# A change to a kernel

A Trainium2 kernel in raw Bass. Each change is traced through the code before it is run; then its result is given, and at the end why.

## The inputs

From the reference program:

~~~python
D_MODEL = 1024
BATCH = 1
SEQ = 256
DEPTH = 2
N_A_LAYERS = DEPTH // 2
N_B_LAYERS = DEPTH - N_A_LAYERS
HEAD_DIM = 64
RWKV_HEADS = D_MODEL // HEAD_DIM
DECAY_LORA = 64
AAA_LORA = 64
GATE_LORA = 160
ATTN_HEADS = D_MODEL // HEAD_DIM
KV_HEADS = 4
GROUP = ATTN_HEADS // KV_HEADS
WINDOW = 128
BLOCK = 128
D_FF = 2816
CONV_WIDTH = 3
RMS_EPS = 1e-6
GN_EPS = 64e-5
NEG_INF = -1e30
N_MIXERS = 2
CHUNK = 128
GMLP_WIDTH = 2 * D_MODEL
GMLP_GROUPS = 8
GMLP_GROUP_DIM = GMLP_WIDTH // GMLP_GROUPS
FOX_HEAD_DIM = 64
FOX_HEADS = D_MODEL // FOX_HEAD_DIM
FOX_WIDTH = FOX_HEADS * FOX_HEAD_DIM
Q_BLOCK = 128
D_FF_2 = 4 * D_MODEL
N_GMLP = (DEPTH + 1) // 2
N_FOX = DEPTH // 2
LN_EPS = 1e-5
_drawn_inputs = setup_inputs
def setup_inputs(seed=0):
    out = dict(first_inputs(seed))
    for name, value in second_inputs(seed + 1).items():
        if name != "x":
            out[name + "_2"] = value
    return out
def setup_inputs(seed=0):
    import zlib
    import numpy as np
    out = dict(_drawn_inputs(seed))
    spreads = {}
    factors = {'w_decay1': 8.0,
     'w_decay2': 8.0,
     'sinks': 5.565,
     'conv_b': 3.408,
     'gmlp_ln_g_2': 8.0,
     'gmlp_ln_b_2': 8.0,
     'fox_q_g_2': 30.947,
     'fox_k_g_2': 33.54,
     'mix_norm_g_2': 5.824,
     'mlp_norm_g_2': 3.805}
    for name, (base, spread) in spreads.items():
        noise = np.random.default_rng([zlib.crc32(name.encode()), seed]).standard_normal(out[name].shape)
        drawn = base * np.exp(spread * noise) if base else spread * noise
        out[name] = __import__('jax').numpy.asarray(drawn.astype(out[name].dtype))
    for name, factor in factors.items():
        out[name] = (out[name] * factor).astype(out[name].dtype)
    return out
~~~

## The kernel

This version passes the check below. Parts that the changes do not touch are left out, as marked.

~~~python
from contextlib import ExitStack
import concourse.bass as bass
from concourse import mybir
ACT = mybir.ActivationFunctionType
ALU = mybir.AluOpType
F32 = mybir.dt.float32
F32R = mybir.dt.float32r
AXX = mybir.AxisListType.X
P = 128
T = 256
NT = T // P
D = 1024
NF = D // P
# ... lines 14 to 16 left out
NP1 = FF1 // 256
NP2 = 4096 // 256
NPG = 2048 // 256
KAPPA = 0.6065306597126334
RMS_EPS, GN_EPS, LN_EPS = 1e-6, 64e-5, 1e-5
RAW, RING = 6, 3
# ... lines 23 to 29 left out
W_Q, W_KZ, W_KD, W_V = 2048, 4096, 6144, 7168
AT_S, AT_PT, AT_ST = 12288, 13440, 14208
# ... lines 32 to 37 stand in the diff
    def u(w, c):
        return ("U", w, c)
# ... lines 40 to 42 left out
        at[name] = len(slots)
# ... lines 44 to 97 left out
def build(nc, A, out):
    slots, at = weight_stream(A)
    special = [n for n, s in enumerate(slots) if s[0] in ("L1A", "L1G", "L2", "G2", "KEPT")]
    def unit0(n):
        return 2 * (n - sum(s < n for s in special))
    unit_slot = [(n, j) for n in range(len(slots)) if n not in special for j in range(2)]
    stages = core_stages()
    stage_no = {s: k for k, s in enumerate(stages)}
    with ExitStack() as ctx:
# ... lines 107 to 113 left out
        uhi = sb("uhi", [P, RING, 1024], F32R)
        ulo = sb("ulo", [P, RING, 1024], F32R)
        xn_hi = sb("xn_hi", [P, NF, T], F32R)
# ... lines 117 to 123 stand in the diff
        ones = sb("ones", [P, P])
        bones = sb("bones", [P, P])
# ... lines 126 to 133 left out
        ps = ctx.enter_context(nc.psum_tensor("ps", [P, 4096], F32))
        def S(off, n=2048):
            return sc_[:, off:off + n]
        def bank(b, n=512, off=0):
            return ps[:, 512 * b + off:512 * b + off + n]
        def acc(tok, half=None, base=0):
# ... lines 140 to 244 left out
        lo_done = sem("lo_done")
        unit_done = sem("unit_done")
# ... lines 247 to 255 left out
        x_ready = sem("x_ready")
# ... lines 257 to 270 left out
        xhi_done = sem("xhi_done")
        xlo_done = sem("xlo_done")
# ... lines 273 to 309 left out
        y_done = sem("y_done")
# ... lines 311 to 315 left out
        prod_done = sem("prod_done")
# ... lines 317 to 324 left out
        att_on = sem("att_on")
# ... lines 326 to 340 left out
        vln_done = sem("vln_done")
# ... lines 342 to 344 left out
        xsum_done = sem("xsum_done")
# ... lines 346 to 361 left out
        dve_step = sem("dve_step")
# ... lines 363 to 377 left out
        def raw_unit(n, j):
            r = raw[:, n % RAW, :]
            if n in O_EARLY:
                r = S((S_X, S_MB)[O_EARLY.index(n)])
            if kind(n) == "D":
# ... lines 383 to 393 stand in the diff
        def split_hi(act, m, i=None):
            if m >= len(unit_slot):
                return
            n, j = slot_of(m)
            k, u = (0, 0) if i is None else (16 * i, 12 * i)
            if n in O_EARLY:
# ... lines 400 to 407 stand in the diff
                return
            n, j = slot_of(m)
            u = 0 if i is None else 12 * i
# ... lines 411 to 419 stand in the diff
            return m0 + units[1]
        def mm(o, l, r, start, stop):
            return nc.tensor.matmul(o, l, r, start=start, stop=stop, skip_group_check=True)
        def u_unit(pe, m, o, mhi, mlo, i=None):
# ... lines 424 to 437 stand in the diff
                mm(outs[0], w[0][0][:, k, :], mhi[:, k, :], k == 0, False)
                mm(outs[0], w[0][1][:, k, :], mhi[:, k, :], False, False)
# ... lines 440 to 448 stand in the diff
                        pe.wait_ge(lo_split, n0 + k + 1)
                    last = mm(outs[j], w[j][0][:, k, :], mlo[:, k, :], False, k == NF - 1)
                last.then_inc(unit_done, 1)
# ... lines 452 to 458 stand in the diff
                t = slice(P * tok, P * tok + P)
                for half in range(2):
                    c = slice(512 * half, 512 * half + 512)
                    mm(acc(tok, half, base), lhi[:, t], wh[:, c], first, False)
                    mm(acc(tok, half, base), lhi[:, t], wl[:, c], False, False)
                if n0 is None:
                    for half in range(2):
                        c = slice(512 * half, 512 * half + 512)
                        last = mm(acc(tok, half, base), llo[:, t], wh[:, c], False, final)
            if n0 is not None:
                pe.wait_ge(xlo_done, n0)
                for tok in range(NT):
                    t = slice(P * tok, P * tok + P)
                    for half in range(2):
                        c = slice(512 * half, 512 * half + 512)
                        last = mm(acc(tok, half, base), llo[:, t], wh[:, c], False, final)
            return last.then_inc(unit_done, 1)
        XS_PIECES = [(0, 0), (0, 2), (1, 0), (1, 1), (1, 2)]
# ... lines 477 to 483 stand in the diff
            for half in range(2):
                for j in range(2):
                    if half == 0:
                        pe.wait_ge(lo_done, m + j + 1)
# ... lines 488 to 491 left out
            last.then_inc(unit_done, 1)
            for half in range(2):
                if half and beside is not None:
                    beside()
                products(1, 1, half, True).then_inc((half_ps, unit_done)[half], 1)
        def d_gemm(pe, name, lhi, llo, nk=NF, base=0, before=None, by_token=False, n0=None, beside=None):
            m0 = unit0(at[name])
            for k in range(nk - 2 if by_token else nk):
                if before is not None:
                    before(k)
                d_unit(pe, m0 + k, lhi[:, k, :], llo[:, k, :], k == 0, k == nk - 1, base=base,
                       n0=None if n0 is None else n0 + k + 1)
            if by_token:
                if before is not None:
                    before(nk - 2)
                d_last_pair(pe, m0 + nk - 2, lhi[:, nk - 2:nk, :], llo[:, nk - 2:nk, :], base, beside)
        block = ctx.enter_context(nc.Block())
        @block.sync
        def _(sp):
            for n in range(NT):
                sp.dma_start(x_sb[:, n, :], A["x"][0][P * n:P * n + P, :]).then_inc(x_in[n], 16)
            def load(n, i=None):
# ... lines 514 to 516 left out
                if n >= RAW:
                    o = n - RAW
                    if o in special:
                        sp.wait_ge(*[(lora_ps, 2), (lora2_ps, 4), (lora_ps, 4), (gate_ps, 2), (y_done, 4),
# ... lines 521 to 523 left out
                    else:
                        sp.wait_ge(lo_done, (0 if i is None else 12 * i) + unit0(o) + 2)
# ... lines 526 to 605 left out
        def _(pool):
# ... lines 607 to 652 left out
            blocks = gb[:, 0, 0:512].rearrange("p (k t) -> p k t", t=P)
# ... lines 654 to 683 left out
            pool.wait_ge(x_ready, 1)
# ... lines 685 to 698 left out
            pool.wait_ge(x_ready, 3)
            pool.dma_start(S(G_W, 1024).rearrange("p (g s) -> p g s", s=P),
# ... lines 701 to 706 stand in the diff
            pool.dma_start(S(F_WF, 128).rearrange("p (k h) -> p k h", h=H),
# ... lines 708 to 733 left out
        def _(pe):
            def gated_transposes(tok, b):
                for f in range(4):
# ... lines 737 to 746 stand in the diff
                        pe.wait_ge(x_part, 2 * n - 1 + b)
                    if n and tok == 1 and b == 2:
                        pe.wait_ge(x_ready, n)
                    for f in range(2):
                        c = (2 * b + f) * P
                        last = nc.tensor.transpose(turned(n, 2 * b + f)[:, P * tok:P * tok + P],
                                                   (x_sb if n else xs)[:, tok, c:c + P], ident[:, :])
# ... lines 754 to 761 stand in the diff
                for tok in range(NT):
                    last = nc.tensor.transpose(bank(3 + TURNED[n], P, P * tok), xscale(tok).to_broadcast([P, P]), ident[:, :])
                last.then_inc(spread_ps, 1)
            def proj(name, q0, mhi, mlo, pairs=4, n0=None, hi_split=xhi_done, lo_split=xlo_done, between=None,
                     last=None):
                m0 = unit0(at[name])
                for q in range(pairs):
# ... lines 769 to 774 left out
                    outs = [bank((4 if q0 < 18 else 0) + (q0 + q) % 4, T, T * j) for j in range(2)]
# ... lines 776 to 995 left out
            for st in stages[6:]:
                core(*st)
                if st == ("u", 3, 0):
                    for b in range(2):
                        pe.wait_ge(y_done, 1 + b)
# ... lines 1001 to 1004 left out
            for tok in range(NT):
                t = slice(P * tok, P * tok + P)
                if tok == 1:
                    for b in range(2):
                        pe.wait_ge(y_done, 3 + b)
                        gated_transposes(1, b)
                for j in range(5):
                    if j % 4 == 0:
                        pe.wait_ge(xlo_done, 4 * tok + (4 if j else 2))
                    if tok == 0:
                        pe.wait_ge(lo_done, m + j + 1)
                    wh, wl = ring_of(m + j)
# ... lines 1017 to 1023 left out
                    if tok == 1:
                        last.then_inc(unit_done, 1)
            d_unit(pe, m + 5, xn_hi[:, 5, :], xn_lo[:, 5, :], False, False, base=4)
            d_last_pair(pe, m + NF - 2, xn_hi[:, NF - 2:NF, :], xn_lo[:, NF - 2:NF, :], 4)
            def conv_ffn(l, split):
                m0, HP0 = unit0(at[f"ffn{l}"]), l * NP1
                def up(p, i=None):
                    k = 0 if i is None else 2 * i
                    m = m0 if p == 0 else m0 + 4 + 6 * (p - 1) if p < NP1 - 1 else m0 + 6 * NP1 - 10
                    for part in range(2):
                        if p >= 2:
# ... lines 1035 to 1041 stand in the diff
                            if p == 0 and j == 0:
                                spread_scale(1 + 2 * l)
# ... lines 1044 to 1069 left out
            conv_ffn(0, 8)
            norm(2)
# ... lines 1072 to 1078 stand in the diff
                    for tok in range(NT):
                        t, o = slice(P * tok, P * tok + P), bank(tok)
                        mm(o, xm_hi[:, k, t], wh[:, j, :], k == 0, False)
                        mm(o, xm_hi[:, k, t], wl[:, j, :], False, False)
                for j in range(2):
                    k = 2 * e + j
                    pe.wait_ge(xlo_done, 8 * 2 + k + 1)
                    for tok in range(NT):
                        last = mm(bank(tok), xm_lo[:, k, P * tok:P * tok + P], wh[:, j, :], False, k == NF - 1)
                last.then_inc(unit_done, 1)
            def swa_keys():
                spread_scale(2)
                pe.wait_ge(kdup_done, 2)
                pe.wait_ge(xlo_done, 8 * 4)
# ... lines 1093 to 1101 left out
            def attention(a, name, q, k, v):
                N0 = 16 * a
                def half_transposes(s, tok):
                    pe.wait_ge(att_on, 4 * a + 2 * s + 2)
# ... lines 1106 to 1142 left out
                def before(k):
# ... lines 1144 to 1148 left out
                d_gemm(pe, name, xn_hi, xn_lo, base=4, before=before, by_token=True,
                       beside=(lambda: norm_tok(7, 0)) if a else None)
# ... lines 1151 to 1158 left out
            norm(4)
            m = unit0(at["gv"])
            for h in range(2):
# ... lines 1162 to 1168 stand in the diff
            pe.wait_ge(aux_in, 16 * 5)
            pe.wait_ge(gv_done, 2)
            for g in range(NPG):
# ... lines 1172 to 1174 left out
            mu_, md, HP0 = unit0(at["gu"]), unit0(at["gd"]), 2 * NP1
            vg = S(G_V, 4096).rearrange("p (n c) -> p n c", c=2048)
            wst = S(G_W, 1024).rearrange("p (g t) -> p g t", t=P)
            def gate_up(p):
                if p == 2:
                    pe.wait_ge(ws_done, 1)
                if p >= 4:
                    pe.wait_ge(scaled_done, 4 * NP1 + p - 3)
                for j in range(2):
                    u_unit(pe, mu_ + 2 * p + j, bank(p % 4, T, T * j), xn_hi, xn_lo)
            def spatial(p):
                if p == 0:
                    pe.wait_ge(vln_done, 2)
                if p >= 4:
                    pe.wait_ge(prod_done, HP0 + p - 3)
# ... lines 1190 to 1195 left out
            def gate_down(q):
                pe.wait_ge(hlo_done, HP0 + q + 1)
                if q == 0:
                    pe.wait_ge(scaled_done, 4 * NP1 + NPG)
# ... lines 1200 to 1216 left out
            def mlp(l, split):
                m0, HP0 = unit0(at[f"mlp{l}"]), 2 * NP1 + NPG + l * NP2
                def up(p, i=None):
                    if p >= 3:
                        pe.wait_ge(act_done, (0 if i is None else 3 * i) + HP0 + p - 2)
# ... lines 1222 to 1228 stand in the diff
                def down(q, i=None):
# ... lines 1230 to 1248 left out
                up(NP2 - 2)
# ... lines 1250 to 1258 stand in the diff
                wf = S(F_WP, 128).rearrange("p (k h) -> p k h", h=H)
                o = bank(0, T)[0:H, :]
                for k in range(NF):
                    last = mm(o, wf[:, k, :], f3(S(F_V))[:, k, :], k == 0, k == NF - 1)
                last.then_inc(flog_ps, 1)
            def head_transposes(which, b0):
                pe.wait_ge(fn_done, 2 * which + 2)
                for b in range(4):
                    for f in range(2):
                        for tok in range(NT):
                            c = (2 * b + f) * P
                            last = nc.tensor.transpose(bank(b0 + b, P, T * f + P * tok), xs[:, tok, c:c + P],
# ... lines 1271 to 1279 stand in the diff
                    head_transposes(0, 4)
            def before_fg(k):
                if k == 5:
                    head_transposes(1, 0)
            d_gemm(pe, "fk", xn_hi, xn_lo, base=4, before=before_fk, n0=8 * 7)
            pe.wait_ge(flog_sc, 1)
            pe.wait_ge(spread_done, 5)
            d_gemm(pe, "fq", xn_hi, xn_lo, before=before_fq)
            pe.wait_ge(fz_done, 8)
            d_gemm(pe, "fg", xn_hi, xn_lo, base=4, before=before_fg)
            pe.wait_ge(fz_done, 16)
            d_gemm(pe, "fv", xn_hi, xn_lo)
            pe.wait_ge(fgate_done, 2)
            pe.wait_ge(cum_in, 32)
# ... lines 1294 to 1300 stand in the diff
            nxt = [0]
            def upto(m):
                while nxt[0] < m:
                    split_hi(act, nxt[0])
                    nxt[0] += 1
# ... lines 1306 to 1317 left out
            def rms(n, tok):
                A_(xs[:, tok, :], x_sb[:, tok, :], ACT.Square, accum_out=stat[:, tok:tok + 1]).then_inc(sq_done, 1)
                act.wait_ge(sq_done, NT * n + tok + 1)
                A_(stat[:, 2 + tok:3 + tok], stat[:, tok:tok + 1], ACT.Sqrt, bias=epsc[:, 0:1], scale=1.0 / D)\
                    .then_inc(rms_done, 1)
            def x_squares(n, tok):
                if tok:
                    act.wait_ge(x_ready, n)
# ... lines 1326 to 1328 left out
            def x_roots(n):
                act.wait_ge(xsq_done, NT * n)
# ... lines 1331 to 1334 left out
            def out_root(k, tok):
                act.wait_ge(hsq_done, 4 * k + 2 * tok + 2)
                act.wait_ge(heps_done, NT * k + tok + 1)
                A_(stat[:, 10 + tok:11 + tok], stat[:, 30 + tok:31 + tok], ACT.Sqrt, bias=stat[:, 28 + tok:29 + tok])\
                    .then_inc(hrms_done, 1)
            def boundary(n, nxt_units, k=None, base=0):
                if k is not None:
# ... lines 1342 to 1347 left out
                    act.wait_ge(unit_done, nxt_units)
# ... lines 1349 to 1351 left out
            def split_x(s, e, g, dst=xn_hi):
                for b in range(4):
                    act.wait_ge(tr_done, 4 * e + b + 1)
                    if s == 3:
                        act.wait_ge(xlo_done, 8 * 2 + 2 * b + 2)
                    for f in range(2):
                        sc = 1.0 if g is None else col(g + 2 * b + f)
                        A_(dst[:, 2 * b + f, :], turned(e - (e > 1), 2 * b + f), ACT.Copy, scale=sc).then_inc(xhi_done, 1)
            def proj(name, dst, pairs=4, scale=1.0, func=ACT.Copy, between=None, squares=None,
                     square_cols=None, after=None):
                m0 = unit0(at[name])
                for q in range(pairs):
                    upto(m0 + 2 * q + 5)
                    act.wait_ge(unit_done, m0 + 2 * q + 2)
# ... lines 1366 to 1378 left out
                    if after is not None and q in after:
# ... lines 1380 to 1386 stand in the diff
                act.wait_ge(x_in[tok], 16)
# ... lines 1388 to 1394 left out
            for f in range(NF):
# ... lines 1396 to 1398 left out
                A_(xn_hi[:, f, :], f3(S(S_W))[:, f, :], ACT.Copy).then_inc(rhi_done, 1)
# ... lines 1400 to 1432 left out
            def gates():
                act.wait_ge(lo_done, unit0(at["kept"] - RAW) + 2)
# ... lines 1435 to 1447 left out
            act.wait_ge(unit_done, 24)
            act.wait_ge(lo_done, unit0(at["kept"] + 1 - RAW) + 2)
# ... lines 1450 to 1519 left out
            def conv_ffn(l):
# ... lines 1521 to 1538 left out
                def hid_hi(q, i=None):
                    k, u = (0, 0) if i is None else (2 * i, 12 * i)
                    act.wait_ge(prod_done, k + HP0 + q + 1)
                    if (q >= 2 or i is not None) and q < NP1 - 1:
                        act.wait_ge(unit_done, u + m0 + 6 * q - 2)
                    A_(hid(xm_hi, ffn_buf(q)), S(C_H, 512).rearrange("p (f t) -> p f t", t=T), ACT.Copy)\
                        .then_inc(hhi_done, 1)
# ... lines 1546 to 1558 stand in the diff
                    whole(3, i)
                whole(8)
                for q, ends in FFN_TAIL:
# ... lines 1562 to 1578 left out
            act.wait_ge(unit_done, m + 4)
# ... lines 1580 to 1596 left out
            def attention(a, name, fox):
                N0, m0 = 16 * a, unit0(at[name])
                st = S(AT_ST, 160).rearrange("p (h k) -> p h k", k=10)
                def half_hi(s):
                    for b in range(2):
                        act.wait_ge(att_ot, 4 * a + 2 * s + b + 1)
                        f = 4 * s + 2 * b
                        A_(xn_hi[:, f:f + 2, :], f3(bank(2 * s + b)), ACT.Copy).then_inc(att_ohi, 1)
# ... lines 1605 to 1632 left out
            for h in range(2):
                upto(m + 8 * h + 11)
                act.wait_ge(unit_done, m + 8 * h + 8)
# ... lines 1636 to 1638 left out
            mu_, md, HP0 = unit0(at["gu"]), unit0(at["gd"]), 2 * NP1
# ... lines 1640 to 1648 left out
            def gate_act(q):
                upto(mu_ + 2 * q + (5 if q < NPG - 1 else 4))
                act.wait_ge(scaled_done, 4 * NP1 + q + 1)
# ... lines 1652 to 1654 left out
            def gate_hi(q):
                act.wait_ge(prod_done, HP0 + q + 1)
                if q >= 3:
                    act.wait_ge(unit_done, md + 2 * q - 4)
                A_(hid(xm_hi, q % 3), S(C_H, 512).rearrange("p (f t) -> p f t", t=T), ACT.Copy).then_inc(hhi_done, 1)
            gate_hi(0)
            gate_act(NPG - 1)
            warm(ACT.Sqrt)
# ... lines 1663 to 1669 stand in the diff
                m0, HP0 = unit0(at[f"mlp{l}"]), 2 * NP1 + NPG + l * NP2
                def relu(q, i=None):
                    m = m0 + 2 if q == 0 else m0 + 4 * q - (2 if q == NP2 - 1 else 0)
                    act.wait_ge(unit_done, (0 if i is None else 12 * i) + m)
                    if q >= 1 or i is not None:
                        act.wait_ge(prod_done, (0 if i is None else 3 * i) + HP0 + q)
                    A_(S(C_A, 512), bank(4 * l + q % 3), ACT.Relu).then_inc(act_done, 1)
                def hid_hi(q, i=None):
                    act.wait_ge(prod_done, (0 if i is None else 3 * i) + HP0 + q + 1)
                    if q >= 3 or i is not None:
                        act.wait_ge(unit_done, (0 if i is None else 12 * i) + m0 + 4 * q - 6)
                    A_(hid(xm_hi, q % 3), S(C_H, 512).rearrange("p (f t) -> p f t", t=T), ACT.Copy)\
                        .then_inc(hhi_done, 1)
                def whole(p, i=None):
# ... lines 1684 to 1692 stand in the diff
                for q, units in MLP_TAIL:
                    relu(q)
                    hid_hi(q)
                    nxt[0] = split_all(split_hi, act, m0, units)
# ... lines 1697 to 1705 left out
            mk, mq, mg, mv, mo = (unit0(at[n]) for n in ("fk", "fq", "fg", "fv", "fo"))
            def head_squares(m, base):
                act.wait_ge(unit_done, m + 8)
                act.wait_ge(xscale_done, 6)
                for tok in range(NT):
                    A_(S(F_V + D * tok, D), acc(tok, base=base), ACT.Square, scale=xscale(tok)).then_inc(fsq_done, 1)
# ... lines 1712 to 1746 left out
            act.wait_ge(unit_done, mg + 8)
# ... lines 1748 to 1751 left out
            act.wait_ge(unit_done, mv + 8)
            act.wait_ge(fss_done, 4)
            A_(S(F_V, D), acc(0), ACT.Copy, scale=xscale(0)).then_inc(v_done, 1)
# ... lines 1755 to 1762 left out
        def _(dve):
            nxt = [0]
            def upto(m):
                while nxt[0] < m:
                    split_lo(dve, nxt[0])
                    nxt[0] += 1
# ... lines 1769 to 1794 left out
            def scale_squared(n):
                dve.wait_ge(xsq_done, NT * n)
# ... lines 1797 to 1804 left out
            def split_x(s, g, hi=xn_hi, lo=xn_lo):
                for b in range(4):
                    dve.wait_ge(xhi_done, 8 * s + 2 * b + 2)
                    for f in range(2):
                        src, h, l = turned(s - (s > 2), 2 * b + f), hi[:, 2 * b + f, :].bitcast(F32), lo[:, 2 * b + f, :]
                        if g is None:
                            TT(l, src, h, ALU.subtract).then_inc(xlo_done, 1)
                        else:
                            STT(l, src, col(g + 2 * b + f), h, ALU.mult, ALU.subtract).then_inc(xlo_done, 1)
            def out_norm(n, nxt_units, k, row, loads, base=0):
                dve.wait_ge(gb_in[row], 16 * loads)
                for tok in range(NT):
# ... lines 1817 to 1825 left out
                    dve.wait_ge(hrms_done, NT * k + tok + 1)
                    step(nc.vector.reciprocal(stat[:, 12 + tok:13 + tok], stat[:, 10 + tok:11 + tok]))
                    for c, done in (((slice(0, D), x_tok),),
# ... lines 1829 to 1831 left out
                        STT(x_sb[:, tok, c], xs[:, tok, c], stat[:, 12 + tok:13 + tok], x_sb[:, tok, c],
                            ALU.mult, ALU.add).then_inc(done, 1)
            def add_out(n, nxt_units, base=0, times=False):
                for tok, s, v, c, done in ((0, half_ps, 3 * n - 1, slice(0, D), x_tok), (1, half_ps, 3 * n, slice(0, 256), x_part),
# ... lines 1836 to 1838 left out
                    if times:
                        ins = STT(x_sb[:, tok, c], acc(tok, base=base)[:, c], xscale(tok), x_sb[:, tok, c], ALU.mult, ALU.add)
                    else:
                        ins = TT(x_sb[:, tok, c], x_sb[:, tok, c], acc(tok, base=base)[:, c], ALU.add)
                    ins.then_inc(done, 1)
# ... lines 1844 to 1850 stand in the diff
            for j, k in enumerate((1, 4)):
                c = slice(64 * j, 64 * j + 64)
                mu = vec[:, V_MU + 8 * k:V_MU + 8 * k + 8].unsqueeze(2).to_broadcast([P, NF, HD])
# ... lines 1854 to 1916 left out
            TT(S(S_MA).rearrange("p (k t) -> p k t", t=HD), G4,
               sm[:, 48:80].unsqueeze(2).to_broadcast([P, 4 * NF, HD]), ALU.subtract).then_inc(dd_done, 1)
# ... lines 1919 to 2012 left out
            def beside(stage):
# ... lines 2014 to 2049 left out
            for k, (name, i, g) in enumerate(stages):
# ... lines 2051 to 2077 left out
                if name in ("sb", "sk"):
# ... lines 2079 to 2092 left out
                    if name == "sb":
                        dve.wait_ge(adt_done, 2 * (2 * i + g) + 1)
                        TT(core_buf(g, "Y0"), core_buf(g, "Ad"), eye(8), ALU.add).then_inc(adt_done, 1)
                    beside((name, i, g))
                    continue
                if name == "rs":
                    r = core_u(i // 2)[:, i % 2, 4 * g:4 * g + 4, :]
                    TT(r, r, by_head(o[0][:, 0:256]), ALU.add).then_inc(moved[ring_bank[k][0]], 1)
# ... lines 2101 to 2128 left out
            def conv_ffn(l):
                m0, HP0 = unit0(at[f"ffn{l}"]), l * NP1
                c_ = [S(C_A, 512).rearrange("p (f t) -> p f t", t=T), S(C_B, 512).rearrange("p (f t) -> p f t", t=T)]
                def taps(q, i=None):
                    u, k, c = (0, 0, 0) if i is None else (12 * i, 2 * i, 4 * i)
                    m = m0 + 4 if q == 0 else m0 + 8 + 6 * (q - 1) if q < NP1 - 1 else m0 + 6 * (NP1 - 1)
                    dve.wait_ge(unit_done, u + m)
# ... lines 2136 to 2148 left out
                def prod(q, i=None):
# ... lines 2150 to 2152 left out
                    for t in range(2):
                        last = STT(S(C_H + T * t, T), c_[1][:, t, :],
                                   vec[:, bass.ds(V_CB + 44 * l + 22 + 2 * q + t + c, 1)], S(C_G + T * t, T),
                                   ALU.add, ALU.mult)
                    last.then_inc(prod_done, 1)
# ... lines 2158 to 2170 stand in the diff
                    whole(2, i)
                    whole(3, i)
                whole(8)
                for q, ends in FFN_TAIL:
# ... lines 2175 to 2198 left out
            for q in range(4):
                upto(min(m + 2 * q + 5, m + 10))
                dve.wait_ge(unit_done, m + 2 * q + 2)
# ... lines 2202 to 2204 left out
            def attention(a, name, fox):
# ... lines 2206 to 2215 left out
                def scaled(s, n):
# ... lines 2217 to 2221 left out
                    else:
                        last.then_inc(att_on, 1)
                def gated(s, n):
                    if fox:
                        cs = slice(512 * s, 512 * s + 512)
                        gate = S(F_G).rearrange("p (n c) -> p n c", c=D)
                        TT(xs[:, n, cs], xs[:, n, cs], gate[:, n, cs], ALU.mult).then_inc(att_on, 1)
# ... lines 2229 to 2300 left out
            mu_, md, HP0 = unit0(at["gu"]), unit0(at["gd"]), 2 * NP1
            vg = S(G_V, 4096).rearrange("p (n c) -> p n c", c=2048)
            def gate_scale(q):
                upto(mu_ + 2 * q + (5 if q < NPG - 1 else 4))
                dve.wait_ge(unit_done, mu_ + 2 * q + 2)
# ... lines 2306 to 2311 left out
            for q in range(NPG - 1):
# ... lines 2313 to 2316 left out
                if 1 <= q < 3:
                    dve.wait_ge(gc_done, q)
                    STT(vg[:, q - 1, :], vg[:, q - 1, :], stat[:, 25 + q:26 + q], S(G_LB, 2048), ALU.mult, ALU.add)\
                        .then_inc(vln_done, 1)
            upto(md + 1)
            def gate(q):
# ... lines 2323 to 2328 left out
                TT(S(C_H, 512), S(C_A, 512), S(G_U + 512 * q, 512), ALU.mult).then_inc(prod_done, 1)
                hid_lo(HP0 + q, q % 3, 0)
            gate(0)
            gate_scale(NPG - 1)
# ... lines 2333 to 2339 stand in the diff
            def mlp(l):
                m0, HP0 = unit0(at[f"mlp{l}"]), 2 * NP1 + NPG + l * NP2
                def square(q, i=None):
# ... lines 2343 to 2346 left out
                    TT(S(C_H, 512), S(C_A, 512), S(C_A, 512), ALU.mult).then_inc(prod_done, 1)
                def whole(p, i=None):
# ... lines 2349 to 2357 stand in the diff
                for q, units in MLP_TAIL:
# ... lines 2359 to 2365 left out
            mlp(0)
# ... lines 2367 to 2375 stand in the diff
                for tok in range(NT):
# ... lines 2377 to 2393 left out
            def head_half(which, b0, dst, g):
                for b in range(4):
                    dve.wait_ge(ft_ps, 4 * which + b + 1)
                    TS(fox_z(dst)[64:128, 2 * b:2 * b + 2, 1, :], f3(bank(b0 + b))[64:128], g[64:128, :], None, ALU.mult)\
# ... lines 2398 to 2403 stand in the diff
            TT(S(F_T2, T)[0:H, :], bank(0, T)[0:H, :], tokscale[0:H, :], ALU.mult).then_inc(flog_sc, 1)
# ... lines 2405 to 2419 left out
            nc.vector.tensor_tensor_scan(S(F_CUM, T)[0:H, :], ones[0:H, 0:1].to_broadcast([H, T]), z, 0.0,
                                         ALU.mult, ALU.add).then_inc(cum_done, 1)
# ... lines 2422 to 2425 left out
            dve.wait_ge(unit_done, mv + 8)
# ... lines 2427 to 2454 left out
~~~

## The check

Each version is built for the chip and then run in the instruction-level simulator with its race detector on. The run must end, and the outputs must be finite and agree with the reference within bounds. A version can fail by a data race, a semaphore race, a deadlock, NaN or inf, wrong values, a read of memory that it has not written, or a refusal by the build. The simulator fills memory that was never written with NaN and refuses most reads of bytes that still belong to an earlier tile.

## Change 1, to the kernel above

~~~diff
--- before.py
+++ after.py
@@ -32,6 +32,7 @@
 AT_MASK, AT_SINK, AT_SNEG = 14368, 14752, 14768
 F_QZ, F_KZ, F_V, F_G, F_WF, F_BF, F_WP = 0, 4096, 8192, 10240, 15776, 15904, 15905
 F_CUM, F_T1, F_T2 = 12288, 12544, 12800
+EXTRA_AT = 8192
 G_V, G_W, G_BS, G_LG, G_LB, G_U = 2048, 6144, 7168, 8192, 10240, 12288
 def weight_stream(A):
     slots, at = [], {}
@@ -117,7 +118,9 @@
         xn_lo = sb("xn_lo", [P, NF, T], F32R)
         xm_hi = sb("xm_hi", [P, NF, T], F32R)
         xm_lo = sb("xm_lo", [P, NF, T], F32R)
+        scratch_at = nc.sbuf_base
         sc_ = sb("scratch", [P, SCRATCH])
+        more = nc.alloc_sbuf_tensor_at("more", [P, 3, 2, 1024], F32R, offset=scratch_at + 4 * EXTRA_AT)
         gb = sb("gb", [P, 3, D])
         vec = sb("vec", [P, 640])
         ident = sb("ident", [P, P])
@@ -383,11 +386,41 @@
                 return r[:, 1024 * j:1024 * j + 1024]
             return r.rearrange("p (k c) -> p k c", c=256)[:, :, 128 * j:128 * j + 128]
         O_AHEAD = [unit0(at["o"]) + RING, unit0(at["o"]) + RING + 1]
+        EXTRA_FROM = {"ffn0": unit0(at["ffn0"]) + 1, "gd": unit0(at["gd"]) + 3, "fo": unit0(at["fo"]) + 5}
+        EXTRA_TO = {"ffn0": unit0(at["gv"]) + 4, "gd": unit0(at["fk"]) + 4, "fo": len(unit_slot)}
+        LAST_EXTRA = (unit0(at["ao"]), unit0(at["ffn1"]))
+        GD_THIRD = unit0(at["gd"]) + 11
+        def home(m):
+            if m in O_AHEAD:
+                return ("ahead", O_AHEAD.index(m))
+            r = m % 6
+            zone = [k for k in EXTRA_FROM if EXTRA_FROM[k] <= m < EXTRA_TO[k]]
+            if r < 3 or not zone:
+                return ("ring", m % RING)
+            if r == 5 and (LAST_EXTRA[0] <= m < LAST_EXTRA[1] or zone[0] == "gd" and m < GD_THIRD):
+                return ("ring", m % RING)
+            return ("extra", r - 3)
+        HOME = [home(m) for m in range(len(unit_slot))]
+        BEFORE = [max([k for k in range(m) if HOME[k] == HOME[m]], default=None) for m in range(len(unit_slot))]
         def ring_of(m):
-            if m not in O_AHEAD:
-                return uhi[:, m % RING, :], ulo[:, m % RING, :]
-            e = O_AHEAD.index(m)
+            kind_, e = HOME[m]
+            if kind_ == "ring":
+                return uhi[:, e, :], ulo[:, e, :]
+            if kind_ == "extra":
+                return more[:, e, 0, :], more[:, e, 1, :]
             return [b[:, 4 * e:4 * e + 4, :].rearrange("p f t -> p (f t)") for b in (xm_hi, xm_lo)]
+        def extra_free(act, m):
+            if m == EXTRA_FROM["ffn0"]:
+                act.wait_ge(y_done, 4)
+                act.wait_ge(lo_done, unit0(at["o"]) + 4)
+            if m == LAST_EXTRA[1] + 1:
+                act.wait_ge(att_on, 4)
+            if m == EXTRA_FROM["gd"]:
+                act.wait_ge(vln_done, 2)
+            if m == GD_THIRD:
+                act.wait_ge(prod_done, 2 * NP1 + 4)
+            if m == EXTRA_FROM["fo"]:
+                act.wait_ge(att_on, 8)
         def ring_unit(buf, m, n):
             r = ring_of(m)[0 if buf is uhi else 1]
             return r if kind(n) == "D" else r.rearrange("p (k c) -> p k c", c=128)
@@ -400,8 +433,12 @@
                 act.wait_ge(o_in[O_EARLY.index(n)], 16)
             else:
                 act.wait_ge(landed[n % RAW], k + landed_at(n))
-            if m >= RING and m not in O_AHEAD:
-                act.wait_ge(unit_done, u + m - RING + 1)
+            if i is None:
+                extra_free(act, m)
+                if BEFORE[m] is not None:
+                    act.wait_ge(unit_done, BEFORE[m] + 1)
+            else:
+                act.wait_ge(unit_done, u + m - 5)
             nc.scalar.activation(ring_unit(uhi, m, n), raw_unit(n, j), ACT.Copy).then_inc(hi_done, 1)
         def split_lo(dve, m, i=None):
             if m >= len(unit_slot):
@@ -411,9 +448,9 @@
             dve.wait_ge(hi_done, u + m + 1)
             nc.vector.tensor_tensor(ring_unit(ulo, m, n), raw_unit(n, j),
                                     ring_unit(uhi, m, n).bitcast(F32), ALU.subtract).then_inc(lo_done, 1)
-        FFN_TAIL = ((8, ((55, 56), (56, 57), (57, 59))), (9, ((59, 60), (60, 61), (61, 62))),
-                    (10, ((62, 63), (63, 64), (64, 67))))
-        MLP_TAIL = ((12, (53, 57)), (13, (57, 59)), (14, (59, 61)), (15, (61, 65)))
+        FFN_TAIL = ((8, ((56, 57), (57, 58), (58, 60))), (9, ((60, 61), (61, 62), (62, 64))),
+                    (10, ((64, 65), (65, 66), (66, 70))))
+        MLP_TAIL = ((12, (54, 58)), (13, (58, 60)), (14, (60, 62)), (15, (62, 68)))
         def split_all(split, eng, m0, units):
             for k in range(*units):
                 split(eng, m0 + k)
@@ -424,14 +461,16 @@
             u = 0 if i is None else 12 * i
             pe.wait_ge(lo_done, u + m + 1)
             for k in range(NF):
-                wh, wl = (b[:, m % RING, 128 * k:128 * k + 128] for b in (uhi, ulo))
+                wh, wl = (b[:, 128 * k:128 * k + 128] for b in ring_of(m))
                 mm(o, wh, mhi[:, k, :], k == 0, False)
                 mm(o, wh, mlo[:, k, :], False, False)
                 last = mm(o, wl, mhi[:, k, :], False, k == NF - 1)
             return last.then_inc(unit_done, 1)
-        def u_units_first(pe, m, outs, mhi, mlo, n0, hi_split, lo_split):
-            w = [[b[:, (m + j) % RING, :].rearrange("p (k c) -> p k c", c=128) for b in (uhi, ulo)] for j in range(2)]
+        def u_units_first(pe, m, outs, mhi, mlo, n0, hi_split, lo_split, halfway=None):
+            w = [[b.rearrange("p (k c) -> p k c", c=128) for b in ring_of(m + j)] for j in range(2)]
             for k in range(NF):
+                if k == NF // 2 and halfway is not None:
+                    halfway()
                 pe.wait_ge(hi_split, n0 + k + 1)
                 if k == 0:
                     pe.wait_ge(lo_done, m + 1)
@@ -440,9 +479,14 @@
                 if k == 0:
                     pe.wait_ge(hi_done, m + 2)
                 mm(outs[1], w[1][0][:, k, :], mhi[:, k, :], False, False)
-            pe.wait_ge(lo_done, m + 2)
-            for k in range(NF):
-                mm(outs[1], w[1][1][:, k, :], mhi[:, k, :], False, False)
+                if halfway is not None:
+                    if k == 0:
+                        pe.wait_ge(lo_done, m + 2)
+                    mm(outs[1], w[1][1][:, k, :], mhi[:, k, :], False, False)
+            if halfway is None:
+                pe.wait_ge(lo_done, m + 2)
+                for k in range(NF):
+                    mm(outs[1], w[1][1][:, k, :], mhi[:, k, :], False, False)
             for j in range(2):
                 for k in range(NF):
                     if j == 0:
@@ -452,7 +496,7 @@
         def d_unit(pe, m, lhi, llo, first, final, i=None, base=0, n0=None):
             u = 0 if i is None else 12 * i
             pe.wait_ge(lo_done, u + m + 1)
-            wh, wl = uhi[:, m % RING, :], ulo[:, m % RING, :]
+            wh, wl = ring_of(m)
             if n0 is not None:
                 pe.wait_ge(xhi_done, n0)
             for tok in range(NT):
@@ -477,7 +521,7 @@
         def d_last_pair(pe, m, lhi, llo, base=0, beside=None):
             def products(tok, j, half, final):
                 t, c = slice(P * tok, P * tok + P), slice(512 * half, 512 * half + 512)
-                wh, wl = uhi[:, (m + j) % RING, c], ulo[:, (m + j) % RING, c]
+                wh, wl = (b[:, c] for b in ring_of(m + j))
                 mm(acc(tok, half, base), lhi[:, j, t], wh, False, False)
                 mm(acc(tok, half, base), lhi[:, j, t], wl, False, False)
                 return mm(acc(tok, half, base), llo[:, j, t], wh, False, final)
@@ -701,6 +745,7 @@
                            A["gmlp_w_s_2"][0].rearrange("g t s -> t g s")).then_inc(aux_in, 16)
             pool.dma_start(S(G_BS, 1024), A["gmlp_b_s_2"].rearrange("a g t -> a (g t)").to_broadcast([P, 1024]))\
                 .then_inc(aux_in, 16)
+            pool.wait_ge(unit_done, unit0(at["gv"]) + 1)
             pool.dma_start(S(G_LG, 2048), A["gmlp_ln_g_2"][0:1, :].to_broadcast([P, 2048])).then_inc(aux_in, 16)
             pool.dma_start(S(G_LB, 2048), A["gmlp_ln_b_2"][0:1, :].to_broadcast([P, 2048])).then_inc(aux_in, 16)
             pool.wait_ge(tr_done, 4 * 7)
@@ -737,10 +782,10 @@
                     c = (4 * b + f) * P
                     last = nc.tensor.transpose(bank(b, P, P * f), YG[:, tok, c:c + P], ident[:, :])
                 last.then_inc(tr_done, 1)
-            def norm_tok(n, tok):
+            def norm_tok(n, tok, blocks=range(4)):
                 if n and tok == 0:
                     pe.wait_ge(x_tok, n)
-                for b in range(4):
+                for b in blocks:
                     if n == 0 and (tok, b) in XS_PIECES:
                         pe.wait_ge(xs_done, XS_PIECES.index((tok, b)) + 1)
                     if n and tok == 1 and b < 2:
@@ -754,8 +799,10 @@
                     if tok == 1:
                         last.then_inc(tr_done, 1)
             def norm(n):
-                for tok in range(NT):
-                    norm_tok(n, tok)
+                norm_tok(n, 0)
+                norm_tok(n, 1, range(2) if n else range(4))
+            def norm_rest(n):
+                norm_tok(n, 1, range(2, 4))
             def spread_scale(n):
                 pe.wait_ge(xscale_done, n)
                 pe.wait_ge(xlo_done, 8 * n + (16 if n >= 2 else 8))
@@ -1035,7 +1082,8 @@
                             pe.wait_ge(scaled_done, 2 * k + 2 * (HP0 + p) - 3 + part)
                         outs = [bank(4 + 2 * (p % 2) + part, T, T * j) for j in range(2)]
                         if p == 0 and part == 0:
-                            u_units_first(pe, m, outs, xn_hi, xn_lo, split, xhi_done, xlo_done)
+                            u_units_first(pe, m, outs, xn_hi, xn_lo, split, xhi_done, xlo_done,
+                                          lambda: norm_rest(1 + 2 * l))
                             continue
                         for j in range(2):
                             u_unit(pe, m + 2 * part + j, outs[j], xn_hi, xn_lo, i)
@@ -1072,7 +1120,9 @@
             m = unit0(at["kvd"])
             for e in range(4):
                 pe.wait_ge(lo_done, m + e + 1)
-                wh, wl = (b[:, (m + e) % RING, :].rearrange("p (k c) -> p k c", c=512) for b in (uhi, ulo))
+                if e == 2:
+                    norm_rest(2)
+                wh, wl = (b.rearrange("p (k c) -> p k c", c=512) for b in ring_of(m + e))
                 for j in range(2):
                     k = 2 * e + j
                     pe.wait_ge(xhi_done, 8 * 2 + k + 1)
@@ -1162,7 +1212,8 @@
                 for k in range(NF):
                     d_unit(pe, m + 8 * h + k, xn_hi[:, k, :], xn_lo[:, k, :], k == 0, k == NF - 1, base=4 * h,
                            n0=8 * 5 + k + 1 if h == 0 else None)
-                    if h == 0 and k == 2:
+                    if h == 0 and k == 3:
+                        norm_rest(4)
                         spread_scale(4)
                 if h == 0:
                     pe.wait_ge(spread_done, 4)
@@ -1222,7 +1273,8 @@
                     m = m0 if p == 0 else m0 + 2 + 4 * (p - 1) if p < NP2 - 1 else m0 + 4 * NP2 - 8
                     outs = [bank(4 * l + p % 3, T, T * j) for j in range(2)]
                     if p == 0:
-                        u_units_first(pe, m, outs, xn_hi, xn_lo, split, xhi_done, xlo_done)
+                        u_units_first(pe, m, outs, xn_hi, xn_lo, split, xhi_done, xlo_done,
+                                      lambda: norm_rest(5 + 2 * l))
                         return
                     for j in range(2):
                         u_unit(pe, m + j, outs[j], xn_hi, xn_lo, i)
@@ -1250,9 +1302,9 @@
                 up(NP2 - 1)
                 for q in (NP2 - 3, NP2 - 2, NP2 - 1):
                     down(q)
-            norm_tok(5, 1)
+            norm_tok(5, 1, range(2))
             mlp(0, 48)
-            norm_tok(6, 1)
+            norm_tok(6, 1, range(2))
             def forget_logits():
                 pe.wait_ge(wf_done, 1)
                 pe.wait_ge(xsum_done, 1)
@@ -1271,9 +1323,10 @@
                                                        ident[:, :])
                     last.then_inc(ft_ps, 1)
             def before_fk(k):
-                if k == 3:
+                if k == 4:
+                    norm_rest(6)
                     spread_scale(6)
-                if k == 5:
+                if k == 6:
                     forget_logits()
             def before_fq(k):
                 if k == 5:
@@ -1294,7 +1347,7 @@
             fv = S(F_V).rearrange("p (n c) -> p n c", c=D)
             attention(1, "fo", lambda h: fox_z(F_QZ)[:, h // 2, h % 2, :], lambda h: fox_z(F_KZ)[:, h // 2, h % 2, :],
                       lambda n, h: fv[:, n, 64 * h:64 * h + 64])
-            norm_tok(7, 1)
+            norm_tok(7, 1, range(2))
             mlp(1, 64)
         @block.scalar
         def _(act):
@@ -1380,7 +1433,7 @@
                         after[q]()
             proj_q = [0]
             def ends(name, nk=NF):
-                upto(unit0(at[name]) + nk + 1)
+                upto(unit0(at[name]) + nk + 4)
             act.wait_ge(built, 1)
             warm(ACT.Sqrt)
             for tok in range(NT):
@@ -1546,13 +1599,13 @@
                 def whole(p, i=None):
                     u0 = m0 + 4 + 6 * (p - 1)
                     taps(p - 1, i)
-                    split_hi(act, u0 + 3, i)
+                    split_hi(act, u0 + 4, i)
                     gelu(p - 1, i)
-                    split_hi(act, u0 + 4, i)
+                    split_hi(act, u0 + 5, i)
                     hid_hi(p - 1, i)
-                    for k in range(5, 9):
+                    for k in range(6, 10):
                         split_hi(act, u0 + k, i)
-                upto(m0 + 7)
+                upto(m0 + 8)
                 whole(1)
                 with act.Fori(0, 3) as i:
                     whole(2, i)
@@ -1663,7 +1716,7 @@
             upto(md + 3)
             gate_hi(1)
             for q in range(NPG):
-                upto(md + min(2 * q + 5, 2 * NPG + 1))
+                upto(md + (2 * q + 5 if q < NPG - 1 else 2 * NPG + 4))
                 if q + 2 < NPG:
                     gate_hi(q + 2)
             def mlp(l):
@@ -1684,9 +1737,9 @@
                     u0 = m0 + 2 + 4 * (p - 1)
                     relu(p - 1, i)
                     hid_hi(p - 1, i)
-                    for k in range(3, 7):
+                    for k in range(4, 8):
                         split_hi(act, u0 + k, i)
-                upto(m0 + 5)
+                upto(m0 + 6)
                 with act.Fori(0, 4) as i:
                     for p in (1, 2, 3):
                         whole(p, i)
@@ -1844,7 +1897,7 @@
             def proj(name, pairs=4):
                 upto(unit0(at[name]) + 2 * pairs + 2)
             def ends(name, nk=NF):
-                upto(unit0(at[name]) + nk + 1)
+                upto(unit0(at[name]) + nk + 4)
             norm()
             l1a = raw[:, special[0] % RAW, :].rearrange("p (s k c) -> p s k c", s=2, c=P)
             dve.wait_ge(landed[special[0] % RAW], landed_at(special[0]))
@@ -2158,13 +2211,13 @@
                 def whole(p, i=None):
                     u0 = m0 + 4 + 6 * (p - 1)
                     taps(p - 1, i)
-                    split_lo(dve, u0 + 3, i)
+                    split_lo(dve, u0 + 4, i)
                     prod(p - 1, i)
-                    split_lo(dve, u0 + 4, i)
+                    split_lo(dve, u0 + 5, i)
                     hid_lo(HP0 + p - 1, (p - 1) % 2, 0 if i is None else 2 * i)
-                    for k in range(5, 9):
+                    for k in range(6, 10):
                         split_lo(dve, u0 + k, i)
-                upto(m0 + 7)
+                upto(m0 + 8)
                 spread_out(1 + 2 * l, 1 + 2 * l)
                 whole(1)
                 with dve.Fori(0, 3) as i:
@@ -2333,7 +2386,7 @@
             upto(md + 3)
             gate(1)
             for q in range(NPG):
-                upto(md + min(2 * q + 5, 2 * NPG + 1))
+                upto(md + (2 * q + 5 if q < NPG - 1 else 2 * NPG + 4))
                 if q + 2 < NPG:
                     gate(q + 2)
             add_out(5, unit0(at["mlp0"]))
@@ -2349,9 +2402,9 @@
                     u0 = m0 + 2 + 4 * (p - 1)
                     square(p - 1, i)
                     hid_lo(HP0 + p - 1, (p - 1) % 3, 0 if i is None else 3 * i)
-                    for k in range(3, 7):
+                    for k in range(4, 8):
                         split_lo(dve, u0 + k, i)
-                upto(m0 + 5)
+                upto(m0 + 6)
                 with dve.Fori(0, 4) as i:
                     for p in (1, 2, 3):
                         whole(p, i)
@@ -2367,9 +2420,6 @@
             add_out(6, unit0(at["fk"]), 4, times=True)
             upto(unit0(at["fk"]) + 2)
             split_x(7, V_MIX + 8)
-            dve.wait_ge(xlo_done, 64)
-            TT(S(F_V), xn_hi[:, :, :].bitcast(F32).rearrange("p f t -> p (f t)"),
-               xn_lo[:, :, :].bitcast(F32).rearrange("p f t -> p (f t)"), ALU.add).then_inc(xsum_done, 1)
             step(TS(fqs, vec[:, V_FQ:V_FQ + 1], SCALE, None, ALU.mult))
             mk, mq, mg, mv, mo = (unit0(at[n]) for n in ("fk", "fq", "fg", "fv", "fo"))
             def head_norms(which):
@@ -2398,6 +2448,10 @@
                         .then_inc(fz_done, 1)
             x_scale(6, mk)
             upto(mk + 5)
+            dve.wait_ge(xlo_done, 64)
+            dve.wait_ge(unit_done, mk + 2)
+            TT(S(F_V), xn_hi[:, :, :].bitcast(F32).rearrange("p f t -> p (f t)"),
+               xn_lo[:, :, :].bitcast(F32).rearrange("p f t -> p (f t)"), ALU.add).then_inc(xsum_done, 1)
             spread_out(5, 6)
             upto(mk + 8)
             dve.wait_ge(flog_ps, 1)
~~~

### Trace

1. Hunks, in order.
 - `EXTRA_AT`/`more`: three extra hi/lo weight slots laid over scratch, 3*2*1024 = 6144 floats, 8192..14336.
 - `home`, `HOME`, `BEFORE`, `ring_of`, `extra_free`: slot per unit, previous user per unit, and waits on y_done, lo_done, att_on, vln_done and prod_done.
 - `split_hi`: waits for `BEFORE[m] + 1`, or for `u + m - 5` in loops.
 - FFN_TAIL, MLP_TAIL, `whole`, `upto`, `ends`: splits run one to three units further ahead.
 - `u_unit`, `d_unit`, `u_units_first`, `d_last_pair`, kvd: address through `ring_of`; `halfway` is added.
 - Pool: `unit_done` wait before G_LG and G_LB.
 - PE: the last two transposes of token 1 move into `norm_rest`; `spread_scale` and `forget_logits` move by a unit.
 - DVE: the `xsum_done` block moves and gains a wait on unit mk+1.

2. Unit numbers. `act.wait_ge(unit_done, 24)` suggests o=24. With visible loop lengths: ffn0=32, kvd=98, q=102, ao=110, ffn1=118, gv=184, gu=200, gd=216, mlp0=232, fk=296, fo=328, mlp1=336, end=400. The q length of 8 and o=24 are inferred, but all three zone starts (33, 219, 333) give m%6=3, extra slot 0, which agrees.

3. Do loop trips reuse slots as `act.wait_ge(unit_done, u + m - 5)` assumes? Each trip moves 12 units, a multiple of 6, so the static `ring_of(m)` names the right slot. Inside a zone the previous user is m-6. The first mlp0 loop unit is m0+6=238, previous user 232, in slot 1. The first ffn loop unit is m0+14, previous user m0+8. The r==5 exception ends at ffn1 and at 227, before either loop begins. The count is exact.

4. FFN splits, run by hand (units relative to m0). `upto(m0 + 8)` covers 0..7. `whole(1)` splits 8..13; 13 waits for unit 7, which is `up(1)` and already has its weights. `whole(2)` splits 14 after unit 8, `down(0)`; its hidden hi and lo were made in `whole(1)`. Unit 19 waits for 13, `up(2)`, gated by scaled values from `whole(1)`. `whole(8)` ends at 55 and the tail begins at 56. In the tail 63 waits for 57 and 69 waits for 63, the second half of `down(9)`, whose hidden values precede it. No cycle; nothing skipped.

5. MLP splits. `whole(p)` splits m0+4p+2..m0+4p+5: trip 1 gives 6..9, trip 12 gives 50..53, and the tail takes 54..67. Unit 57 waits for 51, `up(13)`; 67 waits for 61, `down(14)`. The `relu` and `hid_hi` that these two need come earlier. This closes as well.

6. Can `norm_rest` deadlock? PE now needs `lo_done` m+2 before turning blocks 2 and 3, and DVE's `split_x` sticks on those blocks. Units m and m+1 must therefore be split before DVE enters `split_x`; kvd needs three, gv and fk four. FFN_TAIL ends at 66+4, MLP_TAIL at 64+4, the gd loop at `2 * NPG + 4`, and `ends` at `nk + 4`. Each supplies four. For fk, `upto(unit0(at["fk"]) + 2)` is then already satisfied. Call sites of `ends` are omitted; that leaves o, ao and fo unproved, although the constant fits them.

7. Would `nk + 4` itself block on the next stage? After o: 33..35 have no previous extra user, and 32 follows 29. After ao: 118..121 follow 112, 107, 114, 115. After fo: 336..339 follow 330..333. All are units of finished or running stages, so this does not wait on itself. Had `ends("fv")` existed, 331 would wait for 328, but no such call is printed.

8. Extra slots against scratch data, first zone. At 33 ACT waits for `y_done` 4 and `lo_done` o+4. PE also reads YG (in `gb`, not under `more`) in `gated_transposes(1, b)`, which `y_done` alone does not cover. Splits run in order, though, and 30 and 31 wait for units 24 and 25, whose increments come only in `if tok == 1`, after those transposes. TensorE matmuls complete in program order by the Trainium skill's TensorE page, so the read is over.

9. Swa attention uses AT_S..AT_ST from 12288, over extra 2. Unit 113 is sent to the ring by the LAST_EXTRA test, and 119, the next extra-2 user, waits for `att_on` 4, the second half's final count. The last earlier user, 107, precedes the score matmuls on PE. Scratch writes by other engines at that point are partly omitted.

10. Gmlp. 184 is in extra 1, 185 in extra 2. Pool waits for unit 184, so G_LG and G_LB (8192..12288) overlay only finished slots; 185 lies over G_U, written later. 188 on are in the ring. PE's `aux_in` wait for these loads comes after gv, so the delayed Pool queue closes no printed cycle. 219 waits for `vln_done` 2, the read of G_LB. 227 is the first unit in extra 2, over G_U's first four pieces, and waits for prods 0..3. ACT meets 227 at q=4, having issued `gate_hi(5)`, so the producer can advance.

11. Fox. 297 is in extra 0, the F_V bytes. The moved sum waits for `mk + 2`, so 297 has been used. Can PE reach it? Units 296 and 297 need only splits and `split_x`; block 2 comes at k=4. DVE then does `spread_out` and `upto(mk + 8)`; 303 follows 300, which runs after the spread. `forget_logits` at k=6 finds the sum ready. F_T2 over 299 is written after `flog_ps`, later on PE. `xlo_done` 64 is still waited for.

12. The fo zone: 333..335 overlay F_V, F_G and the attention scratch, behind `att_on` 8, after the last gated products. If ACT met 333 before its own second-half work it would hang; that ACT code is omitted.

13. PSUM. Late transposes fill the token-1 half of turned banks 2 and 3 while accumulation runs elsewhere, as the separate `base` of fk shows. A transpose that clears bits leaves data, by the Trainium skill's PSUM page, so token 0's half survives. In `u_units_first`, outs[1] shares outs[0]'s bank; its first product still follows the start at k=0, and reordering the low products only changes the order of a sum.

14. Addressing. `scratch_at` is taken just before `sc_`; the view ends at 14336, below AT_MASK at 14368. Whether the allocator pads is not shown. Operands are F32R SBUF views with the same shapes as the ring.

15. Weighing: no printed line gives a fault. The riskiest new access is weight unit 297 under the F_V sum, closed by `dve.wait_ge(unit_done, mk + 2)`. Residual risk lies in omitted ACT order near `att_on` 8 and in omitted scratch users. The forecast is a pass.

Verdict before the run: it passes the check (chance of passing: 75 in 100).

### Result

The version failed with a data race.

~~~text
PsumBankConflict: PSUM bank conflict (core 0): PE WRITE(ps) and the earlier DVE READ(ps) both use PSUM bank 3, partitions 0-31, and nothing orders them: the earlier instruction is DVE instruction #902 and engine PE is only synchronized with DVE instructions through #901.
Prior Instruction I-12990 : DVE TensorTensor out=[dt.float32@xs_set+1536:[[2048, 128], [1, 512]]] in=[dt.float32@ps_set+1536:[[4096, 128], [1, 512]], dt.float32@gb_set+2560:[[3072, 128], [1, 512]]] op=AluOpType.mult  update:S[dve_step]++1
Current Instruction I-5733 :  PE Matmult out=[dt.float32@ps_set+1536:[[4096, 128], [1, 512]]] in=[dt.float32r@more_49_set+2560:[[6144, 128], [1, 512]], dt.float32r@xn_hi_set+128:[[2048, 128], [1, 128]]] start_tensor_calc=True stop_tensor_calc=False tile_size=(128, 128) tile_position=(0, 0) 
~~~

## Trying a fix

DVE instruction #902 reads `ps` 1536..2047, bank 3, with gain row 2: token 1's second half in `out_norm`. PE's write takes `xn_hi` at offset 128 (k=0, token 1) and `more` at 2560 (slot 1, high, second half): unit 184, the first of `gv`, base 0. `norm(4)` formerly reached block 2's `x_ready` wait. The change stops it after blocks 0 and 1, which wait only for `x_part` 8; the left-out multiply likely follows that increment. `norm_rest(4)` comes after k=3, too late for the write at k=0. The same slip stands at `fk`: `add_out(6, ..., 4, ...)` reads banks 4 to 7, `fk` writes them at base 4, and `norm_rest(6)` comes at k=4. Both need `x_ready` before their first unit; the other stages start in token 0's banks.

~~~diff
--- before.py
+++ after.py
@@ -1208,4 +1208,5 @@
             conv_ffn(1, 32)
             norm(4)
+            pe.wait_ge(x_ready, 4)
             m = unit0(at["gv"])
             for h in range(2):
@@ -1335,4 +1336,5 @@
                 if k == 5:
                     head_transposes(1, 0)
+            pe.wait_ge(x_ready, 6)
             d_gemm(pe, "fk", xn_hi, xn_lo, base=4, before=before_fk, n0=8 * 7)
             pe.wait_ge(flog_sc, 1)
~~~

`x_ready` 4 and 6 come with the last residual update, after every DVE read of the old sums, so banks 3 and 7 are free before the first products. The kernel before the change waited for the same counts before these units, so no new cycle is expected. The late transposes stay late and all extra slots stay. What remains is a second fault hidden behind this one: an omitted scratch user under `more`, or ACT order near `att_on` 8. Chance of passing: 77 in 100.

The patched version passed the check.

The pass confirms that `x_ready` 4 before `gv` closes the reported pair. The wait before `fk` was never tested alone. That `x_ready` follows the last read of the old sums rests on left-out lines for both stages, and so does the place of the multiply after `x_part` 8. The patch cures the race but adds more order than needed: each first unit's products into the other three banks wait too, giving up that overlap. The late transposes and extra slots stay. The patched version was not run on a chip.

## Why change 1 failed

The rule that decides is in the message and in the Trainium skill's PSUM page: two engines on one bank and quadrant must be ordered. Before the change `norm(4)` and `norm_tok(6, 1)` turned all four blocks, so PE passed `pe.wait_ge(x_ready, n)` at b == 2 ahead of `gv` and of `fk`. No message shown reports the `fk` pair.

On a chip the overlap, where it occurs, raises `PSUM_COLLISION` and spoils the read; nothing orders it there either.

The trace in hindsight. Step 13 stopped short at "accumulation runs elsewhere, as the separate `base` of fk shows". The run does not contradict that sentence, but the step asked only whether the late transposes hit an open accumulation. It did not ask which engine last read the banks that the now earlier matmuls overwrite.

Step 6 traced `norm_rest` for deadlock alone and did not list the wait that travels with it, `if n and tok == 1 and b == 2: pe.wait_ge(x_ready, n)`. That line, `base=4 * h` in `gv` and the `d_unit` loop, which reaches token 1, half 1 before any `xlo_done` wait, showed a write to bank 3 with no wait for the whole of x. For `fk` the reader is printed, `add_out(6, unit0(at["fk"]), 4, times=True)`, on the very base that step 13 cited as separation.

So step 15's "no printed line gives a fault" did not hold, and unit 297 under the F_V sum was not the riskiest access. Step 1 also miscounted: `norm_rest` moves two blocks of two transposes each, with their wait, not two transposes. The unit numbers of step 2 agree with the message.

To carry over. When part of a PE prologue is moved past later matmuls, list each wait inside the moved part and check which PSUM banks the matmuls now ahead of it write, and whether another engine's earlier read or write of those banks was ordered only by that wait.
